# A change to a kernel

A Trainium2 kernel in Tile. Each change is traced through the code before it is run; then its result is given, and at the end why.

## The inputs

From the reference program:

~~~python
D_MODEL = 1024
BATCH = 1
SEQ = 512
DEPTH = 2
CHUNK = 64
D_HEAD = 64
QBLOCK = 128
ROPE_THETA = 10000.0
EPS = 1e-6
A_HEADS = 4
A_DV = 2 * D_HEAD
B_HEADS = 8
B_LOOKBACK = 8
B_BAND = (B_LOOKBACK + 1) * CHUNK
B_MAX_REL = 256
B_REL_SIZE = CHUNK + B_MAX_REL
C_HEADS = 4
C_DV = 2 * D_HEAD
N_BRANCH = 3
D_FF = 2816
A_QK = A_HEADS * 2 * D_HEAD
A_V = A_HEADS * A_DV
B_QKV = B_HEADS * D_HEAD
C_QK = C_HEADS * D_HEAD
C_V = C_HEADS * C_DV
SPLITS = (A_QK, A_QK, A_V, B_QKV, B_QKV, B_QKV, C_QK, C_QK, C_V, C_V, N_BRANCH * D_MODEL)
IN_COLS = sum(SPLITS)
kernel_name = "hybrid_gated_diffattn_chunkattn_retention_macaron"
_drawn_inputs = setup_inputs
def setup_inputs(seed: int = 0) -> dict:
    key = jax.random.key(seed)
    ks = iter(jax.random.split(key, 32))
    f32 = jnp.float32
    def nrm(shape, scale):
        return jax.random.normal(next(ks), shape, f32) * scale
    def gain(shape):
        return 1.0 + 0.02 * jax.random.normal(next(ks), shape, f32)
    L = DEPTH
    return {
        "x": jax.random.normal(next(ks), (BATCH, SEQ, D_MODEL), f32),
        "ffn1_norm": gain((L, D_MODEL)),
        "ffn1_w_gate": nrm((L, D_MODEL, D_FF), D_MODEL ** -0.5),
        "ffn1_w_up": nrm((L, D_MODEL, D_FF), D_MODEL ** -0.5),
        "ffn1_w_down": nrm((L, D_FF, D_MODEL), D_FF ** -0.5),
        "mix_norm": gain((L, D_MODEL)),
        "w_in": nrm((L, D_MODEL, IN_COLS), D_MODEL ** -0.5),
        "a_q_norm": gain((L, D_HEAD)),
        "a_k_norm": gain((L, D_HEAD)),
        "a_lambda_q1": nrm((L, D_HEAD), 0.1),
        "a_lambda_k1": nrm((L, D_HEAD), 0.1),
        "a_lambda_q2": nrm((L, D_HEAD), 0.1),
        "a_lambda_k2": nrm((L, D_HEAD), 0.1),
        "a_subln": gain((L, A_DV)),
        "b_q_norm": gain((L, D_HEAD)),
        "b_k_norm": gain((L, D_HEAD)),
        "b_rel_bias": nrm((L, B_HEADS, B_REL_SIZE), 0.5),
        "c_out_norm": gain((L, C_HEADS, C_DV)),
        "w_branch_a": nrm((L, A_V, D_MODEL), A_V ** -0.5),
        "w_branch_b": nrm((L, B_QKV, D_MODEL), B_QKV ** -0.5),
        "w_branch_c": nrm((L, C_V, D_MODEL), C_V ** -0.5),
        "w_out": nrm((L, D_MODEL, D_MODEL), D_MODEL ** -0.5),
        "ffn2_norm": gain((L, D_MODEL)),
        "ffn2_w_gate": nrm((L, D_MODEL, D_FF), D_MODEL ** -0.5),
        "ffn2_w_up": nrm((L, D_MODEL, D_FF), D_MODEL ** -0.5),
        "ffn2_w_down": nrm((L, D_FF, D_MODEL), D_FF ** -0.5),
    }
def setup_inputs(seed=0):
    import zlib
    import numpy as np
    out = dict(_drawn_inputs(seed))
    spreads = {}
    factors = {'ffn1_norm': 3.681,
     'a_q_norm': 5.043,
     'a_k_norm': 4.974,
     'a_lambda_q1': 4.609,
     'a_subln': 13.522,
     'b_q_norm': 8.0,
     'b_k_norm': 8.0,
     'c_out_norm': 20.229,
     'ffn2_norm': 5.435,
     'a_lambda_q2': 4.171,
     'b_rel_bias': 3.462}
    for name, (base, spread) in spreads.items():
        noise = np.random.default_rng([zlib.crc32(name.encode()), seed]).standard_normal(out[name].shape)
        drawn = base * np.exp(spread * noise) if base else spread * noise
        out[name] = __import__('jax').numpy.asarray(drawn.astype(out[name].dtype))
    for name, factor in factors.items():
        out[name] = (out[name] * factor).astype(out[name].dtype)
    return out
~~~

## The kernel

This version passes the check below. Parts that the changes do not touch are left out, as marked.

~~~python
import math
import types
from contextlib import ExitStack
import numpy as np
import concourse.bass as bass
import concourse.tile as tile
from concourse import mybir
from concourse._compat import with_exitstack
F32 = mybir.dt.float32
F32R = mybir.dt.float32r
I32 = mybir.dt.int32
AF = mybir.ActivationFunctionType
ALU = mybir.AluOpType
AX = mybir.AxisListType
P = 128
S = 512
D = 1024
L = 2
DFF = 2816
KD = D // P
NF = DFF // P
NB = S // P
EPS = 1e-6
NEG = -1.0e30
CW = 1024
PER_LAYER = 2 * (3 * NF) + 8 * 4 + 4 + 24 + 12 + 8
C_F1, C_MX, C_F2, C_SUB, C_OUT, C_BQ, C_BK, NCOL = 0, 8, 16, 24, 25, 29, 30, 31
class Queue:
    def __init__(self, model, name, engine):
        self.model, self.name, self.engine = model, name, engine
    def __getattr__(self, op):
        call = getattr(self.engine, op)
        def f(*args, **kw):
            named = dict(zip(("out", "in_", "x"), args), **kw)
            self.model.note(self.name, op, named)
            return call(*args, **kw)
        return f
class Model:
    LAG = dict(pe=210, dve=190, act=230, pool=230)
# ... lines 40 to 42 left out
        self.slots = [0.0] * 8
        self.owner = {}
    @staticmethod
    def key(ap):
        return ap.tensor.name
    def ready(self, ap, eng="pe"):
        end, by = self.wrote.get(self.key(ap), (0.0, eng))
        if by == eng:
            return end + (0 if eng == "pe" else 127)
        return end + self.LAG[by]
    def bank(self, ap):
        i = min(range(8), key=lambda j: self.slots[j])
        self.t["pe"] = max(self.t["pe"], self.slots[i])
        self.slots[i] = 1e15
        self.owner[self.key(ap)] = i
    def free(self, ap):
        end, by = max(self.read.get(self.key(ap), [(0.0, "pe")]))
        self.slots[self.owner.pop(self.key(ap))] = end + self.LAG[by]
    read = {}
    def note(self, eng, op, named):
        aps = {k: a for k, a in named.items() if isinstance(a, bass.AP)}
        outs = [aps[k] for k in ("out", "accum_out") if k in aps]
# ... lines 65 to 86 left out
        at = max([self.t[eng]] + [self.ready(a, eng) for a in ins])
# ... lines 88 to 93 left out
class Kernel:
    def __init__(self, ctx, tc, xt, wstream, cols, bcast, tbias, rope, decay, ident, mask, out):
# ... lines 96 to 101 left out
        self.pool = ctx.enter_context(tc.tile_pool(name="sb", bufs=1))
        self.psum = ctx.enter_context(tc.tile_pool(name="ps", bufs=1, space=bass.MemoryType.PSUM))
        self.dram = ctx.enter_context(tc.tile_pool(name="dr", bufs=1, space=bass.MemoryType.DRAM))
        self.uid = 0
        self.raw = {}
        self.split = {}
        self.n_dma = 0
        self.n_split = 0
# ... lines 110 to 112 left out
        self.preps = []
        self.ends = []
        self.active = []
        self.flags = set()
        self.prio = []
    def name(self, s):
        self.uid += 1
        return f"{s}_{self.uid}"
    def big(self, dt=F32, s="t"):
        return self.pool.tile([P, S], dt, tag="ring", bufs=self.RING, name=self.name(s))
    def small(self, w, s="s"):
        return self.pool.tile([P, w], F32, tag=f"sm{w}", bufs=self.SMALL[w], name=self.name(s))
    def bank(self):
        b = self.psum.tile([P, S], F32, tag="bank", bufs=8, name=self.name("bank"))
        self.model.bank(b)
        return b
    def free(self, bank):
        self.model.free(bank)
    RING = 72
    SMALL = {1: 40, 2: 6, 4: 4, 8: 6, 16: 6, 32: 6}
    RAW = 3
    SPL = 3
    def issue_dma(self):
        i = self.n_dma
        if i >= L * PER_LAYER:
            return
        t = self.pool.tile([P, CW], F32, tag="wraw", bufs=self.RAW, name=self.name("wr"))
        self.nc.sync.dma_start(out=t, in_=self.a["w"][i])
        self.raw[i] = t
        self.n_dma += 1
    def issue_split(self):
        i = self.n_split
        if i >= L * PER_LAYER:
            return
        while self.n_dma <= i:
            self.issue_dma()
        hi = self.pool.tile([P, CW], F32R, tag="whi", bufs=self.SPL, name=self.name("wh"))
        lo = self.pool.tile([P, CW], F32R, tag="wlo", bufs=self.SPL, name=self.name("wl"))
        r = self.raw.pop(i)
        self.nc.scalar.activation(out=hi, in_=r, func=AF.Copy)
        self.nc.vector.tensor_tensor(out=lo, in0=r, in1=hi.bitcast(F32), op=ALU.subtract)
        self.split[i] = (hi, lo)
        self.n_split += 1
        self.issue_dma()
# ... lines 157 to 162 left out
    def mm3(self, out, w, x, start, stop):
        wh, wl = w
        xh, xl = x
        mm = self.nc.tensor.matmul
        mm(out=out, lhsT=wh, rhs=xh, start=start, stop=False)
        self.tick()
        mm(out=out, lhsT=wh, rhs=xl, start=False, stop=False)
        self.tick()
        mm(out=out, lhsT=wl, rhs=xh, start=False, stop=stop)
        self.tick()
    def mm3_side(self, out, w, x, start, stop):
        wh, wl = w
        xh, xl = x
        mm = self.nc.tensor.matmul
        mm(out=out, lhsT=wh, rhs=xh, start=start, stop=False)
        mm(out=out, lhsT=wh, rhs=xl, start=False, stop=False)
        mm(out=out, lhsT=wl, rhs=xh, start=False, stop=stop)
# ... lines 180 to 186 left out
        before = t["pe"]
        if self.step(self.active):
            self.due = t["pe"] + self.PACE * (t["pe"] - before)
    BACKLOG = 6000
    PACE = 0.3
    HEADS = 2
    def admit(self):
        for kind, lst, most in (("e", self.ends, 2), ("h", self.heads, self.HEADS), ("p", self.preps, 1)):
            n = sum(1 for e in self.active if e[2] == kind)
            while n < most and lst and lst[0][1] <= self.flags:
                gen, _ = lst.pop(0)
                self.active.append([0, gen, kind, None])
                n += 1
    def step(self, lst):
        for e in lst:
            if e[3] is not None and e[3] not in self.flags:
                continue
            if e[0] > self.model.t["pe"] or min(self.model.slots) > self.model.t["pe"]:
                continue
            e[3] = None
            try:
                w = next(e[1])
            except StopIteration:
                lst.remove(e)
                return True
            if isinstance(w, str):
                e[3] = w
            else:
                e[0] = max([self.model.ready(a) for a in w], default=0)
            return True
        return False
    def drain(self, until=None):
        while self.ends or self.preps or self.heads or self.active or self.prio:
# ... lines 220 to 228 left out
            self.model.t["pe"] = max(self.model.t["pe"], lst[0][0], min(self.model.slots))
    def rsqrt(self, src, n, mul, add, final=None, out=None):
        v = self.nc.vector
        val = self.small(n, "v")
        if isinstance(add, float):
            v.tensor_scalar(out=val, in0=src, scalar1=mul, scalar2=add, op0=ALU.mult, op1=ALU.add)
        else:
            v.scalar_tensor_tensor(out=val, in0=src, scalar=mul, in1=add, op0=ALU.mult, op1=ALU.add)
        y = out if out is not None else self.small(n, "y")
        t = self.small(n, "n")
        v.tensor_scalar(out=y.bitcast(I32), in0=val.bitcast(I32), scalar1=-0.5,
                        scalar2=float(0x5F3759DF), op0=ALU.mult, op1=ALU.add)
        for _ in range(3):
            v.scalar_tensor_tensor(out=t, in0=y, scalar=-0.5, in1=val, op0=ALU.mult, op1=ALU.mult)
            v.tensor_tensor(out=t, in0=t, in1=y, op=ALU.mult)
            v.scalar_tensor_tensor(out=y, in0=t, scalar=1.5, in1=y, op0=ALU.add, op1=ALU.mult)
        if final is not None:
            v.tensor_scalar(out=y, in0=y, scalar1=final, scalar2=None, op0=ALU.mult)
        return y
    def split2(self, src, s):
        hi, lo = self.big(F32R, s + "h"), self.big(F32R, s + "l")
        self.nc.scalar.activation(out=hi, in_=src, func=AF.Copy)
        self.nc.vector.tensor_tensor(out=lo, in0=src, in1=hi.bitcast(F32), op=ALU.subtract)
        return hi, lo
    def spread(self, cols):
        b = self.bank()
        for i in range(NB):
            self.nc.tensor.transpose(b[:, i * P:(i + 1) * P], cols[:, i:i + 1].to_broadcast([P, P]), self.ident)
        return b
    def norm_part(self, k, gcol):
        nc = self.nc
        x = self.x[k]
        g = self.cols[:, gcol + k:gcol + k + 1]
        hi, lo = self.big(F32R, "xh"), self.big(F32R, "xl")
        nc.scalar.activation(out=hi, in_=x, func=AF.Copy, scale=g)
        nc.vector.scalar_tensor_tensor(out=lo, in0=x, scalar=g, in1=hi.bitcast(F32), op0=ALU.mult, op1=ALU.subtract)
        self.xn.append((hi, lo))
        if k == 0:
            self.acc = self.big(F32, "acc")
            nc.scalar.activation(out=self.acc, in_=x, func=AF.Square)
        else:
            sq = self.big(F32, "sq")
            nc.scalar.activation(out=sq, in_=x, func=AF.Square)
            eng = nc.vector if k == KD - 1 else nc.gpsimd
            eng.tensor_tensor(out=self.acc, in0=self.acc, in1=sq, op=ALU.add)
    def norm_gen(self):
        nc = self.nc
        b = self.bank()
        for i in range(NB):
            nc.tensor.matmul(out=b[:, i:i + 1], lhsT=self.acc[:, i * P:(i + 1) * P], rhs=self.ones[:, 0:1], start=True, stop=True)
        self.rt = self.rsqrt(b[:, 0:NB], NB, 1.0 / D, EPS, out=self.pool.tile([P, NB], F32, tag="rt", bufs=2, name=self.name("rt")))
        self.free(b)
        yield [self.rt]
        b = self.spread(self.rt)
        self.rb = self.pool.tile([P, S], F32, tag="rb", bufs=2, name=self.name("rb"))
        nc.scalar.activation(out=self.rb, in_=b, func=AF.Copy)
        self.free(b)
    def proj(self, xs, n=KD):
        wh, wl = self.chunk()
        b = self.bank()
        for k in range(n):
            c = slice(k * P, (k + 1) * P)
            self.mm3(b, (wh[:, c], wl[:, c]), xs[k], k == 0, k == n - 1)
        return b
    def ffn(self, l, gnext):
        nc = self.nc
        xs = self.xn
        ps = []
        pend = None
        for f in range(NF):
            bg = self.proj(xs)
            if f == 0:
                g = self.norm_gen()
                self.prio.append([0, g, "n", None])
                self.step(self.prio)
            else:
                t = self.big(F32, "t")
                nc.vector.tensor_tensor(out=t, in0=bg, in1=self.rb, op=ALU.mult)
                self.free(bg)
                nc.scalar.activation(out=t, in_=t, func=AF.Silu)
            bu = self.proj(xs)
            if f == 0:
                t = self.big(F32, "t")
                nc.vector.tensor_tensor(out=t, in0=bg, in1=self.rb, op=ALU.mult)
                self.free(bg)
                nc.scalar.activation(out=t, in_=t, func=AF.Silu)
            nc.vector.tensor_tensor(out=t, in0=t, in1=bu, op=ALU.mult)
            self.free(bu)
            ps.append(self.split2(t, "p"))
        rb = self.rb
        self.xn = []
        wt = None
        at = 8
        for m in range(KD):
            b = self.bank()
            for f in range(NF):
                if at == 8:
                    wt, at = self.chunk(), 0
                c = slice(at * P, (at + 1) * P)
                at += 1
                self.mm3(b, (wt[0][:, c], wt[1][:, c]), ps[f], f == 0, f == NF - 1)
            t = self.big(F32, "t")
            nc.vector.scalar_tensor_tensor(out=t, in0=b, scalar=0.5, in1=rb, op0=ALU.mult, op1=ALU.mult)
            self.free(b)
            nc.vector.tensor_tensor(out=self.x[m], in0=self.x[m], in1=t, op=ALU.add)
            if gnext is None:
                nc.sync.dma_start(out=self.a["out"][m], in_=self.x[m])
            else:
                self.norm_part(m, gnext)
            if gnext == C_MX:
                nc.sync.dma_start(out=self.xd[m], in_=self.x[m])
                if m == 1:
                    self.consts = self.layer_consts(l)
    def tokens(self, evac, first=False):
        xs = self.xn
        banks = []
        for q in range(4):
            wh, wl = self.chunk()
            for b in range(NB):
                if q == 0:
                    banks.append(self.bank())
                for kk in range(2):
                    k = 2 * q + kk
                    c = slice(kk * S, (kk + 1) * S)
                    o = slice(b * P, (b + 1) * P)
                    xh, xl = xs[k]
                    mm = self.nc.tensor.matmul
                    mm(out=banks[b], lhsT=xh[:, o], rhs=wh[:, c], start=(k == 0), stop=False)
                    self.tick()
                    mm(out=banks[b], lhsT=xh[:, o], rhs=wl[:, c], start=False, stop=False)
                    self.tick()
                    mm(out=banks[b], lhsT=xl[:, o], rhs=wh[:, c], start=False, stop=(k == KD - 1))
                    self.tick()
                if q == 3:
                    evac(b, banks[b])
                    self.free(banks[b])
            if q == 0 and first:
                g = self.norm_gen()
                self.prio.append([0, g, "n", None])
                self.step(self.prio)
    def evac_qk(self, z, ms):
        nc = self.nc
        def f(b, bank):
            r = self.rt[:, b:b + 1]
            t = self.big(F32, "z")
            nc.scalar.activation(out=t, in_=bank, func=AF.Copy, scale=r)
            z.append(t)
            if ms is not None:
                sq = self.big(F32, "sq")
                nc.scalar.activation(out=sq, in_=bank, func=AF.Square, scale=r)
                nc.vector.tensor_reduce(out=ms[:, b * 8:(b + 1) * 8], in_=sq.rearrange("p (g d) -> p g d", d=64), op=ALU.add, axis=AX.X)
        return f
    def evac_v(self, v):
        nc = self.nc
        def f(b, bank):
            r = self.rt[:, b:b + 1]
            if b < NB - 1:
                hi, lo = self.big(F32R, "vh"), self.big(F32R, "vl")
                nc.scalar.activation(out=hi, in_=bank, func=AF.Copy, scale=r)
                nc.vector.scalar_tensor_tensor(out=lo, in0=bank, scalar=r, in1=hi.bitcast(F32), op0=ALU.mult, op1=ALU.subtract)
                v.append((hi, lo))
            else:
                t = self.big(F32, "v")
                nc.scalar.activation(out=t, in_=bank, func=AF.Copy, scale=r)
                v.append(t)
        return f
    def prep(self, z, ms, out, flag, tabs=None, final=None, gain=None):
        nc = self.nc
        if ms is not None:
            r = self.rsqrt(ms, 32, 1.0 / 64, EPS, final)
            yield []
        for b in range(NB):
            zz = z[b].rearrange("p (g d) -> p g d", d=64)
            if tabs is not None:
                cs, sn = tabs
                u, w = self.big(F32, "u"), self.big(F32, "w")
                uu, ww = (t.rearrange("p (g d) -> p g d", d=64) for t in (u, w))
                bc = lambda t, lo, n: t[:, b, None, lo:lo + n].to_broadcast([P, 8, n])
                nc.gpsimd.tensor_tensor(out=uu, in0=zz, in1=bc(cs, 0, 64), op=ALU.mult)
                nc.vector.tensor_tensor(out=ww[:, :, 0:32], in0=zz[:, :, 32:64], in1=bc(sn, 0, 32), op=ALU.mult)
                nc.vector.tensor_tensor(out=ww[:, :, 32:64], in0=zz[:, :, 0:32], in1=bc(sn, 32, 32), op=ALU.mult)
                yield [u, w]
                nc.vector.tensor_tensor(out=z[b], in0=u, in1=w, op=ALU.add)
            if ms is not None:
                nc.vector.tensor_tensor(out=zz, in0=zz, in1=r[:, b * 8:(b + 1) * 8, None].to_broadcast([P, 8, 64]), op=ALU.mult)
            yield []
        for pr in range(4):
            yield z
            bank = self.bank()
            for b in range(NB):
                nc.tensor.transpose(bank[:, b * P:(b + 1) * P], z[b][:, pr * P:(pr + 1) * P], self.ident)
            yield [bank]
            hi, lo = self.big(F32R, "qh"), self.big(F32R, "ql")
            if gain is None:
                nc.scalar.activation(out=hi, in_=bank, func=AF.Copy)
                nc.vector.tensor_tensor(out=lo, in0=bank, in1=hi.bitcast(F32), op=ALU.subtract)
            else:
                nc.scalar.activation(out=hi, in_=bank, func=AF.Copy, scale=gain)
                nc.vector.scalar_tensor_tensor(out=lo, in0=bank, scalar=gain, in1=hi.bitcast(F32), op0=ALU.mult, op1=ALU.subtract)
            self.free(bank)
            out.append((hi, lo))
        self.flags.add(flag)
    def scores(self, qt, kt, r0, i):
        bank = self.bank()
        n = P * (i + 1)
        w = max(n, 256)
        rows = slice(r0, r0 + 64)
        o = slice(i * P, (i + 1) * P)
        self.mm3_side(bank[:, 0:w], (qt[0][rows, o], qt[1][rows, o]), (kt[0][rows, 0:w], kt[1][rows, 0:w]), True, True)
        return bank
    def softmax(self, bank, i, add, s, e):
        nc = self.nc
        n = P * (i + 1)
        m = self.small(1, "m")
        nc.vector.tensor_tensor_reduce(out=e, in0=bank[:, 0:n], in1=add[:, S - n:S], op0=ALU.add, op1=ALU.min,
                                       scale=-1.0, scalar=3.0e38, accum_out=m)
        self.free(bank)
        nc.scalar.activation(out=e, in_=e, func=AF.Exp, bias=m, scale=-1.0, accum_out=s)
    def weights(self):
        a, b, c = self.big(F32, "e"), self.big(F32, "e"), self.big(F32, "e")
        return [b[:, 3 * P:], a[:, 0:2 * P], b[:, 0:3 * P], c]
    def turned(self):
        t = [self.big(F32R, "pt") for _ in range(5)]
        u = self.pool.tile([P, P], F32, tag="pt3", bufs=2, name=self.name("pt"))
        return [(t[0], t[1]), (t[2][:, 0:3 * P], t[3][:, 0:3 * P]), (t[4][:, 0:2 * P], t[4][:, 2 * P:]), u]
    def transposed(self, es):
        nc = self.nc
        out = self.turned()
        for j in range(NB):
            n = S - j * P
            bank = self.bank()
            for i in range(j, NB):
                nc.tensor.transpose(bank[:, (i - j) * P:(i - j + 1) * P], es[i][:, j * P:(j + 1) * P], self.ident)
            yield [bank]
            if j < NB - 1:
                hi, lo = out[j]
                nc.scalar.activation(out=hi, in_=bank[:, 0:n], func=AF.Copy)
                nc.vector.tensor_tensor(out=lo, in0=bank[:, 0:n], in1=hi.bitcast(F32), op=ALU.subtract)
            else:
                nc.scalar.activation(out=out[j], in_=bank[:, 0:n], func=AF.Copy)
            self.free(bank)
            if j < NB - 1:
                yield []
        return out
    def values(self, pt, v, cols):
        o = self.bank()
        for j in range(NB - 1):
            yield [pt[j][1], v[j][1]]
            self.mm3_side(o[:, j * P:S], (v[j][0][:, cols], v[j][1][:, cols]), pt[j], j == 0, False)
        j = NB - 1
        yield [pt[j], v[j]]
        self.nc.tensor.matmul(out=o[:, j * P:S], lhsT=v[j][:, cols], rhs=pt[j], start=False, stop=True)
        yield [o]
        return o
    def raw_y(self, o, ss, h):
        nc = self.nc
        y, sq = self.big(F32, "yu"), self.big(F32, "sq")
        nc.scalar.activation(out=sq, in_=o, func=AF.Square)
        nc.scalar.activation(out=y, in_=o, func=AF.Copy)
        self.free(o)
        yield [sq]
        b = self.bank()
        for i in range(NB):
            nc.tensor.matmul(out=b[:, i:i + 1], lhsT=sq[:, i * P:(i + 1) * P], rhs=self.ones[:, 0:1], start=True, stop=True)
        yield [b]
        nc.vector.tensor_copy(ss[:, h * 4:h * 4 + 4], b[:, 0:NB])
        self.free(b)
        return y
    def a_head(self, h, st):
        nc = self.nc
        es = self.weights()
        for i in range(NB):
            for c in range(2):
                bank = self.scores(st["q"][h], st["k"][h], 64 * c, i)
                yield [bank]
                s = st["s0"][:, h * 4 + i:h * 4 + i + 1] if c == 0 else self.small(1, "s1")
                n = P * (i + 1)
                e = es[i] if c == 0 else self.big(F32, "e1")[:, 0:n]
                self.softmax(bank, i, self.mask, s, e)
                yield []
            c = self.small(1, "c")
            nc.vector.reciprocal(c, s)
            nc.vector.scalar_tensor_tensor(out=c, in0=c, scalar=st["nlam"], in1=st["s0"][:, h * 4 + i:h * 4 + i + 1], op0=ALU.mult, op1=ALU.mult)
            nc.vector.scalar_tensor_tensor(out=es[i], in0=e, scalar=c, in1=es[i], op0=ALU.mult, op1=ALU.add)
        yield es
        pt = yield from self.transposed(es)
        yield "av"
        o = yield from self.values(pt, st["v"], slice(h * P, (h + 1) * P))
        y = yield from self.raw_y(o, st["ss"], h)
        st["yu"][h] = y
        self.flags.add(f"A{h}")
    def finish(self, st, heads, eps, gains, final, gate, out, flag):
        nc = self.nc
        c = slice(heads[0] * 4, heads[-1] * 4 + 4)
# ... lines 523 to 535 left out
    def b_head(self, h, st):
        nc = self.nc
        tb = self.table()
        es = self.weights()
        for i in range(NB):
            bank = self.scores(st["q"][h // 2], st["k"][h // 2], 64 * (h % 2), i)
            yield [bank]
            s = self.small(1, "s")
            e = es[i]
            self.softmax(bank, i, tb, s, e)
            yield [e]
            nc.vector.reciprocal(s, s)
            nc.vector.tensor_scalar(out=e, in0=e, scalar1=s, scalar2=None, op0=ALU.mult)
        yield es
        pt = yield from self.transposed(es)
        yield "bv"
        pr = h // 2
        o = yield from self.values(pt, st["v"], slice(pr * P, (pr + 1) * P))
        if h % 2 == 0:
            st["y"].append((self.big(F32R, "yh"), self.big(F32R, "yl")))
        hi, lo = st["y"][pr]
        rows = slice(64 * (h % 2), 64 * (h % 2) + 64)
        nc.scalar.activation(out=hi[rows], in_=o[rows], func=AF.Copy)
        nc.vector.tensor_tensor(out=lo[rows], in0=o[rows], in1=hi[rows].bitcast(F32), op=ALU.subtract)
        self.free(o)
        st["n"] += 1
        if st["n"] == 8:
            self.flags.add("yB")
    def c_head(self, h, st):
        nc = self.nc
        qt, kt = st["qk"][h // 2], st["qk"][2 + h // 2]
        rows = slice(64 * (h % 2), 64 * (h % 2) + 64)
        dt = self.table()
        pt = self.turned()
        for j in range(NB):
            bank = self.bank()
            n = S - j * P
            w = max(n, 256)
            o = slice(j * P, (j + 1) * P)
            self.mm3_side(bank[:, 0:w], (kt[0][rows, o], kt[1][rows, o]), (qt[0][rows, S - w:S], qt[1][rows, S - w:S]), True, True)
            yield [bank]
            if j < NB - 1:
                d = self.big(F32, "d")
                nc.vector.tensor_tensor(out=d[:, 0:n], in0=bank[:, 0:n], in1=dt[:, 0:n], op=ALU.mult)
                self.free(bank)
                hi, lo = pt[j]
                nc.scalar.activation(out=hi, in_=d[:, 0:n], func=AF.Copy)
                nc.vector.tensor_tensor(out=lo, in0=d[:, 0:n], in1=hi.bitcast(F32), op=ALU.subtract)
            else:
                nc.vector.tensor_tensor(out=pt[j], in0=bank[:, w - n:w], in1=dt[:, 0:n], op=ALU.mult)
                self.free(bank)
            yield []
        yield "cv"
        o = yield from self.values(pt, st["v"], slice(h * P, (h + 1) * P))
        y = yield from self.raw_y(o, st["ss"], h)
        st["yu"][h] = y
        self.flags.add(f"C{h}")
    def fetch_table(self):
        if self.tables:
            t = self.pool.tile([P, S], F32, tag="tb", bufs=3, name=self.name("tb"))
            self.nc.sync.dma_start(out=t, in_=self.tables.pop(0))
            self.fetched.append(t)
    def table(self):
        self.fetch_table()
        return self.fetched.pop(0)
    def layer_consts(self, l):
        nc = self.nc
        bc = self.pool.tile([P, 512], F32, tag="bcast", bufs=1, name=self.name("bc"))
        nc.sync.dma_start(out=bc, in_=self.a["bcast"][l])
        tabs = []
        for i in range(4):
            t = self.pool.tile([P, NB, 64], F32, tag=f"tab{i}", bufs=1, name=self.name("tab"))
            nc.gpsimd.tensor_tensor(out=t, in0=self.rope[:, i % 2], in1=bc[:, None, i * 64:(i + 1) * 64].to_broadcast([P, NB, 64]), op=ALU.mult)
            tabs.append(t)
        pr = self.pool.tile([P, 2, 64], F32, tag="lamp", bufs=1, name=self.name("lamp"))
        lam = bc[:, 256:512].rearrange("p (a b d) -> p a b d", a=2, b=2)
        nc.gpsimd.tensor_tensor(out=pr, in0=lam[:, :, 0], in1=lam[:, :, 1], op=ALU.mult)
        s = self.small(2, "lam")
        nc.vector.tensor_reduce(out=s, in_=pr, op=ALU.add, axis=AX.X)
        nc.scalar.activation(out=s, in_=s, func=AF.Exp)
        init = 0.8 - 0.6 * math.exp(-0.3 * l)
        nlam = self.pool.tile([P, 1], F32, tag="nlam", bufs=2, name=self.name("nlam"))
        nc.vector.tensor_tensor(out=nlam, in0=s[:, 1:2], in1=s[:, 0:1], op=ALU.subtract)
        nc.vector.tensor_scalar(out=nlam, in0=nlam, scalar1=-init, scalar2=None, op0=ALU.add)
        sub = self.pool.tile([P, 1], F32, tag="sub", bufs=2, name=self.name("sub"))
        nc.vector.tensor_scalar(out=sub, in0=self.cols[:, C_SUB:C_SUB + 1], scalar1=1.0 - init, scalar2=None, op0=ALU.mult)
        return tabs, nlam, sub
    def mixer(self, l, gnext):
        nc = self.nc
        self.flags.clear()
        tabs, nlam, sub = self.consts
        st16 = lambda s: self.pool.tile([P, 16], F32, tag=s, bufs=2, name=self.name(s))
        A = dict(q=[], k=[], v=[], yu=[None] * 4, s0=st16("s0"), ss=st16("ssA"), nlam=nlam, sub=sub)
        B = dict(q=[], k=[], v=[], y=[], n=0, l=l)
        C = dict(qk=[], v=[], yu=[None] * 4, ss=st16("ssC"))
        yA, yC, gate = [], [], []
        msq = lambda: self.pool.tile([P, 32], F32, tag="ms", bufs=2, name=self.name("ms"))
        none = set()
        self.tables = [self.a["tbias"][l, h] for h in range(8)] + [self.a["decay"][h] for h in range(4)]
        self.fetched = []
        self.fetch_table()
        self.fetch_table()
        z, ms = [], msq()
        self.tokens(self.evac_qk(z, ms), first=True)
        self.preps.append((self.prep(z, ms, A["q"], "qA", tabs=tabs[0:2], final=0.125), none))
        z, ms = [], msq()
        self.tokens(self.evac_qk(z, ms))
        self.preps.append((self.prep(z, ms, A["k"], "kA", tabs=tabs[2:4]), none))
        for h in range(4):
            self.heads.append((self.a_head(h, A), {"qA", "kA"}))
        self.tokens(self.evac_v(A["v"]))
        self.flags.add("av")
        self.ends.append((self.a_finish(A, yA), none))
        z, ms = [], msq()
        self.tokens(self.evac_qk(z, ms))
        self.preps.append((self.prep(z, ms, B["q"], "qB", final=0.125, gain=self.cols[:, C_BQ:C_BQ + 1]), {"A2"}))
        z, ms = [], msq()
        self.tokens(self.evac_qk(z, ms))
        self.preps.append((self.prep(z, ms, B["k"], "kB", gain=self.cols[:, C_BK:C_BK + 1]), {"A2"}))
        for h in range(8):
            self.heads.append((self.b_head(h, B), {"qB", "kB"}))
        self.tokens(self.evac_v(B["v"]))
        self.flags.add("bv")
        merged = [None] * KD
        self.branch(0, yA, "yA", merged)
        z = []
        self.tokens(self.evac_qk(z, None))
        self.preps.append((self.prep(z, None, C["qk"], "qkC", tabs=(self.rope[:, 0], self.rope[:, 1])), none))
        for h in range(4):
            self.heads.append((self.c_head(h, C), {"qkC"}))
        self.tokens(self.evac_v(C["v"]))
        self.flags.add("cv")
        for h in range(4):
            b = self.proj(self.xn)
# ... lines 670 to 680 left out
        for m in range(KD):
# ... lines 682 to 684 left out
            self.norm_part(m, gnext)
    def branch(self, br, ys, flag, merged):
        nc = self.nc
        th = []
        for m in range(KD):
            b = self.proj(self.xn)
            t = self.big(F32, "g")
            nc.vector.tensor_tensor(out=t, in0=b, in1=self.rb, op=ALU.mult)
            self.free(b)
            nc.scalar.activation(out=t, in_=t, func=AF.Tanh, scale=0.5)
            th.append(t)
        if flag not in self.flags:
            self.drain(flag)
        if br == 2:
            self.drain()
            self.x = [self.big(F32, "x") for _ in range(KD)]
            for m in range(KD):
                nc.sync.dma_start(out=self.x[m], in_=self.xd[m])
        for m in range(KD):
            if m % 2 == 0:
                wh, wl = self.chunk()
            b = self.bank()
            for k in range(4):
                c = slice(k * 256 + (m % 2) * P, k * 256 + (m % 2 + 1) * P)
                self.mm3(b, (wh[:, c], wl[:, c]), ys[k], k == 0, k == 3)
            t = th[m]
            nc.vector.scalar_tensor_tensor(out=t, in0=t, scalar=1.0, in1=b, op0=ALU.add, op1=ALU.mult)
            self.free(b)
            if br == 0:
                merged[m] = t
            else:
                eng = nc.vector if br == 2 and m > KD - 3 else nc.gpsimd
                eng.tensor_tensor(out=merged[m], in0=merged[m], in1=t, op=ALU.add)
            if br == 2 and m:
                merged[m - 1] = self.split2(merged[m - 1], "mg")
        if br == 2:
            merged[KD - 1] = self.split2(merged[KD - 1], "mg")
    def a_finish(self, A, yA):
        for heads in ((0, 1), (2, 3)):
            for h in heads:
                yield f"A{h}"
            c = slice(heads[0] * 4, heads[-1] * 4 + 4)
            e = self.small(16, "e")
            self.nc.vector.scalar_tensor_tensor(out=e[:, c], in0=A["s0"][:, c], scalar=EPS, in1=A["s0"][:, c], op0=ALU.mult, op1=ALU.mult)
            yield from self.finish(A, heads, e, lambda h: A["sub"], None, None, yA, "yA")
# ... lines 730 to 734 left out
    def run(self):
        nc = self.nc
        with self.tc.manual_schedule():
            const = lambda shape, s: self.pool.tile(shape, F32, tag=s, bufs=1, name=s)
            self.ones = const([P, 2], "ones")
            nc.vector.memset(self.ones, 1.0)
            colt = []
            for l in range(L):
                t = const([P, NCOL], f"cols{l}")
                nc.scalar.dma_start(out=t, in_=self.a["cols"][l])
                colt.append(t)
            self.cols = colt[0]
            self.x = [self.big(F32, "x") for _ in range(KD)]
            self.xd = [self.dram.tile([P, S], F32, tag=f"xd{k}", bufs=1, name=f"xd{k}") for k in range(KD)]
            for k in range(KD):
                (nc.scalar if k % 2 else nc.sync).dma_start(out=self.x[k], in_=self.a["xt"][k])
                if k == 0:
                    self.issue_dma()
            self.ident = const([P, P], "ident")
            self.mask = const([P, S], "mask")
            self.rope = const([P, 2, NB, 64], "rope")
            for t, n in ((self.ident, "ident"), (self.mask, "mask"), (self.rope, "rope")):
                nc.gpsimd.dma_start(out=t, in_=self.a[n])
            while self.n_dma < self.RAW:
                self.issue_dma()
            self.xn = []
            self.issue_split()
            for k in range(KD):
                self.norm_part(k, C_F1)
            for l in range(L):
                self.cols = colt[l]
                self.ffn(l, C_MX)
                self.mixer(l, C_F2)
                if l + 1 < L:
                    self.cols_next = colt[l + 1]
                self.ffn2(l, colt)
    def ffn2(self, l, colt):
        if l + 1 < L:
            self.cols = colt[l + 1]
# ... lines 774 to 776 left out
@with_exitstack
def trunk(ctx: ExitStack, tc: tile.TileContext, *args):
    Kernel(ctx, tc, *args).run()
def _stream(i):
    out = []
    def feature(w):
        k, m = w.shape[0] // P, w.shape[1] // P
        return w.reshape(k, P, m, P).transpose(2, 1, 0, 3)
    def ffn(n, l):
        g, u = (feature(i[f"{n}_w_{s}"][l]).reshape(NF, P, CW) for s in ("gate", "up"))
        out.append(np.stack([g, u], 1).reshape(2 * NF, P, CW))
        d = feature(i[f"{n}_w_down"][l]).transpose(0, 2, 1, 3)
        out.append(d.reshape(NF, 8, P, P).transpose(0, 2, 1, 3).reshape(NF, P, CW))
# ... lines 790 to 805 left out
    cols = np.concatenate([
        col(i["ffn1_norm"], 8), col(i["mix_norm"], 8), col(i["ffn2_norm"], 8), col(i["a_subln"], 1),
        col(i["c_out_norm"], 4), twice(i["b_q_norm"]), twice(i["b_k_norm"])], 2)
# ... lines 809 to 818 left out
    rope = np.stack([np.concatenate([cs, cs], 1), np.concatenate([-sn, sn], 1)])
    rope = rope.reshape(2, NB, P, 64).transpose(2, 0, 1, 3).astype(f)
# ... lines 821 to 823 left out
    mask = np.zeros((P, S), f)
    mask[:64, S - 64:] = NEG
    return dict(xt=i["x"][0].T.reshape(KD, P, S), w=_stream(i), cols=cols, bcast=bcast, tbias=tbias, rope=rope,
                decay=decay, ident=np.eye(P, dtype=f), mask=mask)
def kernel(**inputs):
# ... lines 829 to 832 left out
    for name, a in _layout({k: np.asarray(v) for k, v in inputs.items()}).items():
        a = np.ascontiguousarray(a)
        arrays[f"in_{name}"] = a
        args.append(nc.dram_tensor(f"in_{name}", a.shape, mybir.dt.from_np(a.dtype), kind="ExternalInput").ap())
    args.append(nc.dram_tensor("out_x", (KD, P, S), F32, kind="ExternalOutput").ap())
# ... lines 838 to 842 left out
~~~

## The check

Each version is built for the chip and then run in the instruction-level simulator with its race detector on. The run must end, and the outputs must be finite and agree with the reference within bounds. A version can fail by a data race, a semaphore race, a deadlock, NaN or inf, wrong values, a read of memory that it has not written, or a refusal by the build. The simulator fills memory that was never written with NaN and refuses most reads of bytes that still belong to an earlier tile. Tile gives a tile its slot at its first write; tiles of one tag take their slots in the order in which the code first writes them, while other ready work may be reordered; a deadlock over slots is found when the kernel is built.

## Change 1, to the kernel above

~~~diff
--- before.py
+++ after.py
@@ -190,6 +190,7 @@
     BACKLOG = 6000
     PACE = 0.3
     HEADS = 2
+    WARM = 3
     def admit(self):
         for kind, lst, most in (("e", self.ends, 2), ("h", self.heads, self.HEADS), ("p", self.preps, 1)):
             n = sum(1 for e in self.active if e[2] == kind)
@@ -256,20 +257,28 @@
             self.nc.tensor.transpose(b[:, i * P:(i + 1) * P], cols[:, i:i + 1].to_broadcast([P, P]), self.ident)
         return b
     def norm_part(self, k, gcol):
+        self.norm_split(k, gcol, self.nc.scalar)
+        self.norm_square(k, self.nc.vector if k == KD - 1 else self.nc.gpsimd)
+    def norm_split(self, k, gcol, eng):
         nc = self.nc
         x = self.x[k]
         g = self.cols[:, gcol + k:gcol + k + 1]
         hi, lo = self.big(F32R, "xh"), self.big(F32R, "xl")
-        nc.scalar.activation(out=hi, in_=x, func=AF.Copy, scale=g)
+        if eng is nc.scalar:
+            nc.scalar.activation(out=hi, in_=x, func=AF.Copy, scale=g)
+        else:
+            eng.tensor_scalar(out=hi, in0=x, scalar1=g, scalar2=1.0, op0=ALU.mult, op1=ALU.mult)
         nc.vector.scalar_tensor_tensor(out=lo, in0=x, scalar=g, in1=hi.bitcast(F32), op0=ALU.mult, op1=ALU.subtract)
         self.xn.append((hi, lo))
+    def norm_square(self, k, eng):
+        nc = self.nc
+        x = self.x[k]
         if k == 0:
             self.acc = self.big(F32, "acc")
             nc.scalar.activation(out=self.acc, in_=x, func=AF.Square)
         else:
             sq = self.big(F32, "sq")
             nc.scalar.activation(out=sq, in_=x, func=AF.Square)
-            eng = nc.vector if k == KD - 1 else nc.gpsimd
             eng.tensor_tensor(out=self.acc, in0=self.acc, in1=sq, op=ALU.add)
     def norm_gen(self):
         nc = self.nc
@@ -290,31 +299,36 @@
             c = slice(k * P, (k + 1) * P)
             self.mm3(b, (wh[:, c], wl[:, c]), xs[k], k == 0, k == n - 1)
         return b
-    def ffn(self, l, gnext):
+    def ffn(self, l, gnext, late=1):
         nc = self.nc
         xs = self.xn
         ps = []
-        pend = None
+        def gated(bg):
+            t = self.big(F32, "t")
+            nc.vector.tensor_tensor(out=t, in0=bg, in1=self.rb, op=ALU.mult)
+            self.free(bg)
+            nc.scalar.activation(out=t, in_=t, func=AF.Silu)
+            return t
+        def hidden(t, bu):
+            nc.vector.tensor_tensor(out=t, in0=t, in1=bu, op=ALU.mult)
+            self.free(bu)
+            ps.append(self.split2(t, "p"))
+        held = []
         for f in range(NF):
             bg = self.proj(xs)
             if f == 0:
                 g = self.norm_gen()
                 self.prio.append([0, g, "n", None])
                 self.step(self.prio)
-            else:
-                t = self.big(F32, "t")
-                nc.vector.tensor_tensor(out=t, in0=bg, in1=self.rb, op=ALU.mult)
-                self.free(bg)
-                nc.scalar.activation(out=t, in_=t, func=AF.Silu)
-            bu = self.proj(xs)
-            if f == 0:
-                t = self.big(F32, "t")
-                nc.vector.tensor_tensor(out=t, in0=bg, in1=self.rb, op=ALU.mult)
-                self.free(bg)
-                nc.scalar.activation(out=t, in_=t, func=AF.Silu)
-            nc.vector.tensor_tensor(out=t, in0=t, in1=bu, op=ALU.mult)
-            self.free(bu)
-            ps.append(self.split2(t, "p"))
+            if f < late:
+                bu = self.proj(xs)
+                held.append((bg, bu))
+                continue
+            for hg, hu in held:
+                hidden(gated(hg), hu)
+            held = []
+            t = gated(bg)
+            hidden(t, self.proj(xs))
         rb = self.rb
         self.xn = []
         wt = None
@@ -328,11 +342,15 @@
                 at += 1
                 self.mm3(b, (wt[0][:, c], wt[1][:, c]), ps[f], f == 0, f == NF - 1)
             t = self.big(F32, "t")
-            nc.vector.scalar_tensor_tensor(out=t, in0=b, scalar=0.5, in1=rb, op0=ALU.mult, op1=ALU.mult)
+            cuts = (0, 256, S) if gnext is None and m == KD - 1 else (0, S)
+            for c in (slice(i, j) for i, j in zip(cuts, cuts[1:])):
+                nc.vector.scalar_tensor_tensor(out=t[:, c], in0=b[:, c], scalar=0.5, in1=rb[:, c], op0=ALU.mult, op1=ALU.mult)
+                nc.vector.tensor_tensor(out=self.x[m][:, c], in0=self.x[m][:, c], in1=t[:, c], op=ALU.add)
+                if gnext is None:
+                    nc.sync.dma_start(out=self.a["out"][m][:, c], in_=self.x[m][:, c])
             self.free(b)
-            nc.vector.tensor_tensor(out=self.x[m], in0=self.x[m], in1=t, op=ALU.add)
             if gnext is None:
-                nc.sync.dma_start(out=self.a["out"][m], in_=self.x[m])
+                pass
             else:
                 self.norm_part(m, gnext)
             if gnext == C_MX:
@@ -392,7 +410,7 @@
                 nc.scalar.activation(out=t, in_=bank, func=AF.Copy, scale=r)
                 v.append(t)
         return f
-    def prep(self, z, ms, out, flag, tabs=None, final=None, gain=None):
+    def prep(self, z, ms, out, flag, nq, tabs=None, final=None, gain=None):
         nc = self.nc
         if ms is not None:
             r = self.rsqrt(ms, 32, 1.0 / 64, EPS, final)
@@ -418,23 +436,36 @@
             for b in range(NB):
                 nc.tensor.transpose(bank[:, b * P:(b + 1) * P], z[b][:, pr * P:(pr + 1) * P], self.ident)
             yield [bank]
-            hi, lo = self.big(F32R, "qh"), self.big(F32R, "ql")
+            self.stack(bank, gain, out, pr < nq)
+            self.free(bank)
+        self.flags.add(flag)
+    def stack(self, bank, gain, out, is_q):
+        nc = self.nc
+        two = [self.big(F32R, "qk") for _ in range(2)]
+        low = None if is_q else self.big(F32R, "kl")
+        half = (slice(0, 64), slice(64, P))
+        for t, own in zip(two, half):
             if gain is None:
-                nc.scalar.activation(out=hi, in_=bank, func=AF.Copy)
-                nc.vector.tensor_tensor(out=lo, in0=bank, in1=hi.bitcast(F32), op=ALU.subtract)
+                nc.scalar.activation(out=t[own], in_=bank[own], func=AF.Copy)
             else:
-                nc.scalar.activation(out=hi, in_=bank, func=AF.Copy, scale=gain)
-                nc.vector.scalar_tensor_tensor(out=lo, in0=bank, scalar=gain, in1=hi.bitcast(F32), op0=ALU.mult, op1=ALU.subtract)
-            self.free(bank)
-            out.append((hi, lo))
-        self.flags.add(flag)
-    def scores(self, qt, kt, r0, i):
+                nc.scalar.activation(out=t[own], in_=bank[own], func=AF.Copy, scale=gain[own])
+        for t, own, other in zip(two, half, half[::-1]):
+            dst = t[other] if is_q else low[own]
+            if gain is None:
+                nc.vector.tensor_tensor(out=dst, in0=bank[own], in1=t[own].bitcast(F32), op=ALU.subtract)
+            else:
+                nc.vector.scalar_tensor_tensor(out=dst, in0=bank[own], scalar=gain[own], in1=t[own].bitcast(F32), op0=ALU.mult, op1=ALU.subtract)
+            if not is_q:
+                nc.vector.tensor_copy(t[other], t[own])
+        out += [(t, t[own]) if is_q else (t, low[own]) for t, own in zip(two, half)]
+    def dots(self, out, lhs, rhs):
+        self.nc.tensor.matmul(out=out, lhsT=lhs[0], rhs=rhs[0], start=True, stop=False)
+        self.nc.tensor.matmul(out=out, lhsT=lhs[1], rhs=rhs[1], start=False, stop=True)
+    def scores(self, q, k, i):
         bank = self.bank()
-        n = P * (i + 1)
-        w = max(n, 256)
-        rows = slice(r0, r0 + 64)
+        w = max(P * (i + 1), 256)
         o = slice(i * P, (i + 1) * P)
-        self.mm3_side(bank[:, 0:w], (qt[0][rows, o], qt[1][rows, o]), (kt[0][rows, 0:w], kt[1][rows, 0:w]), True, True)
+        self.dots(bank[:, 0:w], (q[0][:, o], q[1][:, o]), (k[0][:, 0:w], k[1][:, 0:w]))
         return bank
     def softmax(self, bank, i, add, s, e):
         nc = self.nc
@@ -499,7 +530,7 @@
         es = self.weights()
         for i in range(NB):
             for c in range(2):
-                bank = self.scores(st["q"][h], st["k"][h], 64 * c, i)
+                bank = self.scores(st["q"][2 * h + c], st["k"][2 * h + c], i)
                 yield [bank]
                 s = st["s0"][:, h * 4 + i:h * 4 + i + 1] if c == 0 else self.small(1, "s1")
                 n = P * (i + 1)
@@ -538,7 +569,7 @@
         tb = self.table()
         es = self.weights()
         for i in range(NB):
-            bank = self.scores(st["q"][h // 2], st["k"][h // 2], 64 * (h % 2), i)
+            bank = self.scores(st["q"][h], st["k"][h], i)
             yield [bank]
             s = self.small(1, "s")
             e = es[i]
@@ -546,6 +577,7 @@
             yield [e]
             nc.vector.reciprocal(s, s)
             nc.vector.tensor_scalar(out=e, in0=e, scalar1=s, scalar2=None, op0=ALU.mult)
+        self.fetch_table()
         yield es
         pt = yield from self.transposed(es)
         yield "bv"
@@ -563,8 +595,7 @@
             self.flags.add("yB")
     def c_head(self, h, st):
         nc = self.nc
-        qt, kt = st["qk"][h // 2], st["qk"][2 + h // 2]
-        rows = slice(64 * (h % 2), 64 * (h % 2) + 64)
+        q, k = st["qk"][h], st["qk"][4 + h]
         dt = self.table()
         pt = self.turned()
         for j in range(NB):
@@ -572,7 +603,7 @@
             n = S - j * P
             w = max(n, 256)
             o = slice(j * P, (j + 1) * P)
-            self.mm3_side(bank[:, 0:w], (kt[0][rows, o], kt[1][rows, o]), (qt[0][rows, S - w:S], qt[1][rows, S - w:S]), True, True)
+            self.dots(bank[:, 0:w], (k[0][:, o], k[1][:, o]), (q[0][:, S - w:S], q[1][:, S - w:S]))
             yield [bank]
             if j < NB - 1:
                 d = self.big(F32, "d")
@@ -585,6 +616,7 @@
                 nc.vector.tensor_tensor(out=pt[j], in0=bank[:, w - n:w], in1=dt[:, 0:n], op=ALU.mult)
                 self.free(bank)
             yield []
+        self.fetch_table()
         yield "cv"
         o = yield from self.values(pt, st["v"], slice(h * P, (h + 1) * P))
         y = yield from self.raw_y(o, st["ss"], h)
@@ -596,7 +628,6 @@
             self.nc.sync.dma_start(out=t, in_=self.tables.pop(0))
             self.fetched.append(t)
     def table(self):
-        self.fetch_table()
         return self.fetched.pop(0)
     def layer_consts(self, l):
         nc = self.nc
@@ -633,14 +664,14 @@
         none = set()
         self.tables = [self.a["tbias"][l, h] for h in range(8)] + [self.a["decay"][h] for h in range(4)]
         self.fetched = []
-        self.fetch_table()
-        self.fetch_table()
+        for _ in range(3):
+            self.fetch_table()
         z, ms = [], msq()
         self.tokens(self.evac_qk(z, ms), first=True)
-        self.preps.append((self.prep(z, ms, A["q"], "qA", tabs=tabs[0:2], final=0.125), none))
+        self.preps.append((self.prep(z, ms, A["q"], "qA", 4, tabs=tabs[0:2], final=0.125), none))
         z, ms = [], msq()
         self.tokens(self.evac_qk(z, ms))
-        self.preps.append((self.prep(z, ms, A["k"], "kA", tabs=tabs[2:4]), none))
+        self.preps.append((self.prep(z, ms, A["k"], "kA", 0, tabs=tabs[2:4]), none))
         for h in range(4):
             self.heads.append((self.a_head(h, A), {"qA", "kA"}))
         self.tokens(self.evac_v(A["v"]))
@@ -648,10 +679,10 @@
         self.ends.append((self.a_finish(A, yA), none))
         z, ms = [], msq()
         self.tokens(self.evac_qk(z, ms))
-        self.preps.append((self.prep(z, ms, B["q"], "qB", final=0.125, gain=self.cols[:, C_BQ:C_BQ + 1]), {"A2"}))
+        self.preps.append((self.prep(z, ms, B["q"], "qB", 4, final=0.125, gain=self.cols[:, C_BQ:C_BQ + 1]), {"A2"}))
         z, ms = [], msq()
         self.tokens(self.evac_qk(z, ms))
-        self.preps.append((self.prep(z, ms, B["k"], "kB", gain=self.cols[:, C_BK:C_BK + 1]), {"A2"}))
+        self.preps.append((self.prep(z, ms, B["k"], "kB", 0, gain=self.cols[:, C_BK:C_BK + 1]), {"A2"}))
         for h in range(8):
             self.heads.append((self.b_head(h, B), {"qB", "kB"}))
         self.tokens(self.evac_v(B["v"]))
@@ -660,7 +691,7 @@
         self.branch(0, yA, "yA", merged)
         z = []
         self.tokens(self.evac_qk(z, None))
-        self.preps.append((self.prep(z, None, C["qk"], "qkC", tabs=(self.rope[:, 0], self.rope[:, 1])), none))
+        self.preps.append((self.prep(z, None, C["qk"], "qkC", 2, tabs=(self.rope[:, 0], self.rope[:, 1])), none))
         for h in range(4):
             self.heads.append((self.c_head(h, C), {"qkC"}))
         self.tokens(self.evac_v(C["v"]))
@@ -738,32 +769,49 @@
             const = lambda shape, s: self.pool.tile(shape, F32, tag=s, bufs=1, name=s)
             self.ones = const([P, 2], "ones")
             nc.vector.memset(self.ones, 1.0)
-            colt = []
-            for l in range(L):
-                t = const([P, NCOL], f"cols{l}")
-                nc.scalar.dma_start(out=t, in_=self.a["cols"][l])
-                colt.append(t)
+            warm = self.big(F32, "warm")
+            nc.vector.memset(warm, 0.0)
+            nc.scalar.activation(out=warm[:, 0:2], in_=self.ones, func=AF.Silu)
+            b = self.bank()
+            for _ in range(self.WARM):
+                nc.tensor.matmul(out=b, lhsT=warm[:, 0:P], rhs=warm, start=True, stop=True)
+            self.free(b)
+            colt = [const([P, NCOL], f"cols{l}") for l in range(L)]
+            nc.scalar.dma_start(out=colt[0], in_=self.a["cols"][0])
             self.cols = colt[0]
             self.x = [self.big(F32, "x") for _ in range(KD)]
             self.xd = [self.dram.tile([P, S], F32, tag=f"xd{k}", bufs=1, name=f"xd{k}") for k in range(KD)]
-            for k in range(KD):
+            raw = self.pool.tile([P, CW], F32, tag="wraw", bufs=self.RAW, name=self.name("wr"))
+            nc.sync.dma_start(out=self.x[0], in_=self.a["xt"][0])
+            nc.scalar.dma_start(out=raw[:, 0:S], in_=self.a["w"][0, :, 0:S])
+            nc.sync.dma_start(out=raw[:, S:], in_=self.a["w"][0, :, S:])
+            for k in range(1, KD):
                 (nc.scalar if k % 2 else nc.sync).dma_start(out=self.x[k], in_=self.a["xt"][k])
-                if k == 0:
-                    self.issue_dma()
+            self.n_dma = self.n_split = 1
             self.ident = const([P, P], "ident")
             self.mask = const([P, S], "mask")
             self.rope = const([P, 2, NB, 64], "rope")
-            for t, n in ((self.ident, "ident"), (self.mask, "mask"), (self.rope, "rope")):
-                nc.gpsimd.dma_start(out=t, in_=self.a[n])
             while self.n_dma < self.RAW:
                 self.issue_dma()
+            for t, n in ((self.ident, "ident"), (self.mask, "mask"), (self.rope, "rope")):
+                nc.scalar.dma_start(out=t, in_=self.a[n])
+            nc.scalar.dma_start(out=colt[1], in_=self.a["cols"][1])
+            hi = self.pool.tile([P, CW], F32R, tag="whi", bufs=self.SPL, name=self.name("wh"))
+            lo = self.pool.tile([P, CW], F32R, tag="wlo", bufs=self.SPL, name=self.name("wl"))
+            self.split[0] = hi, lo
             self.xn = []
+            for k in range(KD):
+                if k % 2 == 0:
+                    c = slice(k * P, (k + 2) * P)
+                    nc.scalar.activation(out=hi[:, c], in_=raw[:, c], func=AF.Copy)
+                    nc.vector.tensor_tensor(out=lo[:, c], in0=raw[:, c], in1=hi[:, c].bitcast(F32), op=ALU.subtract)
+                self.norm_split(k, C_F1, nc.gpsimd if k % 2 else nc.scalar)
             self.issue_split()
             for k in range(KD):
-                self.norm_part(k, C_F1)
+                self.norm_square(k, nc.vector)
             for l in range(L):
                 self.cols = colt[l]
-                self.ffn(l, C_MX)
+                self.ffn(l, C_MX, 1 if l else 2)
                 self.mixer(l, C_F2)
                 if l + 1 < L:
                     self.cols_next = colt[l + 1]
~~~

### Trace

1. Hunks in order.
 - `WARM = 3` is added.
 - `norm_part` splits into `norm_split` (engine chosen for `hi`) and `norm_square`.
 - `ffn` gains `late`, with `held` pairs of banks.
 - The down-projection tail is cut into column ranges.
 - `prep` takes `nq`; a new `stack` writes two F32R ring tiles per pair, plus `kl` for keys.
 - `dots` replaces three matmuls by two; `scores`, `a_head`, `b_head` and `c_head` index by head.
 - Table fetches (tag `tb`, 3 slots) move to after the scores, with three up front.
 - Start-up gains a warm tile and bank, a two-part DMA of chunk 0, a hand-made split 0 and moved constant DMAs.

2. `norm_split`: is the GPSIMD form legal? `eng.tensor_scalar(out=hi, in0=x, scalar1=g, scalar2=1.0, ...)` has only SBUF operands, and g is a [128,1] column loaded from `colt[0]`. Whatever rounding `hi` gets, `lo` is x·g minus that `hi`, so the pair still sums to x·g. The test `eng is nc.scalar` compares attributes of `self.nc`, whose construction is left out. Later calls take the same `self.nc.scalar` path as before.

3. `ffn`, late=2, layer 0.
 - f=0: bg0, `norm_gen` pushed and stepped, bu0 held. f=1: bg1, bu1 held. f=2: bg2, then `hidden(gated(hg), hu)` twice, then bg2's own pair.
 - Banks live: 5, plus one for `norm_gen`, making 6 of 8.
 - Does `self.rb` exist when `gated` first reads it? Formerly only one projection (24 matmuls) stood between the push and the read; now there are three for late=2 and two for late=1. `tick` is left out, but the room grows.
 - `ps` is appended 0, 1, 2, …, 21, matching `ps[f]`.

4. Ring in `ffn`: x 8, xs 16, `ps` up to 44, and t, whose life ends in the last `split2`: 69 of 72. In the down part it is x 8, `ps` 44, new xn 16, acc, sq and t: 71, the same as before. The last m with `gnext is None` writes t, x and out over 0:256 then 256:512. Each half is written before its DMA, and `free(b)` follows both reads.

5. `stack` for queries. For t0 own=0:64 and for t1 own=64:128. ACT writes `t[own]` from `bank[own]`; DVE then writes `t[other]` = bank[own] − t[own]. Inputs both start at the own partition (one PSUM, one SBUF), and the output starts 64 partitions away. An output starting in another quadrant only makes an instruction held under the Trainium skill's VectorE page; the hang condition needs two SBUF tensor inputs in different quadrants, and here there is one. `gain[own]` starts with the inputs. All 128 rows of t are written: [hi; lo] for t0, [lo; hi] for t1.

6. `stack` for keys: `low[own]` takes the residues, covering both halves of one `kl` tile. `nc.vector.tensor_copy(t[other], t[own])` fills the other half with hi. `out +=` mutates the passed list. Each t is fully written before any 128-row read, so no unwritten half remains.

7. `dots`: is the product set right? For head 0, q[0]=[qh; ql] against k[0]=[kh; kh] gives qh·kh+ql·kh. Then q[1]=qh rows 0:64 against low rows 0:64 gives qh·kl. That equals the former three terms. Odd heads use rows 64:128 on both operands. For `c_head`, k is stationary: kh·qh+kh·ql, then kl·qh.
 - Indices: A uses 2h+c with pair h. B uses h. C has nq=2, so entries 0–3 are queries and 4–7 keys, matching `st["qk"][4 + h]`.
 - Last trip i=3: w=512, o=384:512. First trip i=0: w=256.

8. Accumulation in one bank now mixes a 128-row matmul with a 64-row one. Could those be writes from different row tiles? The Trainium skill's PSUM page records a collision between different row tiles of one tiling mode. Here the full-height instruction occupies every row group, including the half's, so the two cannot run side by side as disjoint tiles do; matmuls also complete in program order. `start=True` is on the first, over the same columns, so the bits are set for the second.

9. Bank reads in `stack`: ACT reads both halves, then DVE reads both. These are same-bank pairs that Tile serializes. `self.free(bank)` follows the last.

10. Tables. Three tiles are fetched; heads 0 and 1 pop two, leaving one. Each b or c head calls `fetch_table` after its last table read and before it can end, and the next head starts only after an end, so `fetched.pop(0)` never meets an empty list. A new `tb` tile always follows a table whose reads were all emitted, so one of three slots is releasable. Twelve tables serve twelve heads, and the guard stops surplus fetches.

11. Ring in the mixer. Keys cost 3 tiles per pair instead of 2.
 - A at two scoring heads: xn 16, q 8, k 12, v 7, es and e1 8 = 51; one B `z` set of four plus sq gives 56, two give 60.
 - In transposition each head holds about 7, with five q/k tiles per scored head gone: 16+10+7+14+8 = 55, plus yu or yA.
 - At `branch(0)` with B heads scoring: 16 + yA 8 + th 8 + 20 + 7 + 8 = 67. One pair transposing: 16+8+8+15+7+14+2 = 70.
 These are close to 72, but the exact overlap depends on `tick`, which is left out. No printed line pushes the sum past 72.

12. Can C overlap worse? After `branch(0)` yA is dead and merged holds 8. C's qk grows from 8 to 10 tiles; B's q/k shrink by five per finished pair. The sum rests on pacing again; no overflow can be shown.

13. Start-up. `warm` is memset whole; ACT writes columns 0:2 from `ones`; three matmuls use `start=True, stop=True`, and the output is unread. `free(b)` finds no reads and uses the default `(0.0, "pe")`. Raw 0 arrives in halves on two queues; k=0, 2, 4, 6 cover 256 columns each, so `hi` and `lo` are filled over 1024.
 - `n_dma = n_split = 1`; the loop issues 1 and 2; `issue_split` pops raw 1, then DMA 3 takes a slot whose raw 0 reads were already emitted. Splits 0 and 1 are live out of 3. One further split ahead would make 3, and the slot after that is the chunk already consumed. `chunk` is left out.

14. Moved DMAs: `ident`, `mask`, `rope` and `cols[1]` are all issued before `ffn`, and their readers come later. `cols[0]` is issued first on the ACT queue, before x.

15. Weighing: no certain fault emerges. The riskiest new access is the 128-row read of `t`, closed by the writes to `t[own]` and `t[other]`. The remaining doubt is a slot deadlock in the 72-tile ring, then the mixed-height accumulation. The forecast is a pass.

Verdict before the run: it passes the check (chance of passing: 73 in 100).

### Result

The version passed the check.

## Why change 1 passed

A near version deadlocked:

~~~text
DeadlockException: Deadlock detected!
Tile tb_904_4652 (needed by I-4653, InstDMACopy from kernel.py::626) is waiting for a slot of tag 'tb' of pool 'sb' (bufs=3); all of that tag's slots are held by tb_409_2530, tb_410_2532, tb_897_4638.
If the tiles on a line above must be live at the same time, raise bufs= for their tag or give some of them another tag.
  line 885, in kernel: with tile.TileContext(nc) as tc:
~~~

From that version to this one:

~~~diff
--- before.py
+++ after.py
@@ -578,4 +578,5 @@
             nc.vector.reciprocal(s, s)
             nc.vector.tensor_scalar(out=e, in0=e, scalar1=s, scalar2=None, op0=ALU.mult)
+        self.fetch_table()
         yield es
         pt = yield from self.transposed(es)
@@ -616,4 +617,5 @@
                 self.free(bank)
             yield []
+        self.fetch_table()
         yield "cv"
         o = yield from self.values(pt, st["v"], slice(h * P, (h + 1) * P))
@@ -627,5 +629,4 @@
             self.fetched.append(t)
     def table(self):
-        self.fetch_table()
         return self.fetched.pop(0)
     def layer_consts(self, l):
@@ -664,6 +665,6 @@
         self.tables = [self.a["tbias"][l, h] for h in range(8)] + [self.a["decay"][h] for h in range(4)]
         self.fetched = []
-        self.fetch_table()
-        self.fetch_table()
+        for _ in range(3):
+            self.fetch_table()
         z, ms = [], msq()
         self.tokens(self.evac_qk(z, ms), first=True)
~~~

Tag `tb` has three slots. The easiest place to break it is the moment a table is fetched while two heads still read theirs.

In the near version two tables are fetched up front and `table` fetches before it pops. The first B head's `table` fills the third slot. The second head's `table` then asks for a fourth tile before any earlier table has had its last softmax emitted. The message says so: tb_904 waits while tb_409, tb_410 and tb_897 hold all slots. Likely tb_409 and tb_410 are the two up-front tables, and tb_897 and tb_904 the first and second B heads' fetches; the message does not name the heads.

Here three tables fill the slots up front and `table` only pops. Each B or C head calls `self.fetch_table()` after its scoring loop. The last `softmax` with `tb`, or the last multiply by `dt`, is therefore already emitted, and one slot can be released. `HEADS = 2` bounds the open heads, and a third starts only after one that has refetched, so `fetched` is not empty.

The deciding rule is that a new tile waits while all slots of its tag are held, which the message shows, and that under `manual_schedule` its waiting DMA holds up everything written after it on its engine; the order comes from the code. The near version gave no program, so nothing reached a chip.

The trace in hindsight. The forecast was right. Step 10 decided it: pop two of three, then refetch only after a head's last table read.

Step 3 is false: "now there are three for late=2". After the push come bu0, bg1, bu1 and bg2, four projections; two for late=1 is right.

Step 11 is false where B heads score: "20 + 7 + 8 = 67". A B head has no `e1`, so two hold 3 + 3 = 6, giving 65.

Steps 3, 11 and 12 lean on the left-out `tick`, step 13 on `chunk` and `note`, and step 8 on an inference about row tiles. The pass settles the ring doubt and, for the simulator only, the mixed-height accumulation. Step 15 ranked the ring as the main doubt and omitted `tb`, where the near version failed.

To carry over. When a prefetch into a tag with few slots moves, count the tiles whose last read is not yet emitted at each fetch, with every concurrent generator open. Where that count already fills the tag's slots, the fetch can deadlock: fetch the next tile after its user's last read of the old one, or raise `bufs=` for the tag.
